# A change to a kernel

A Trainium2 kernel in Tile. Each change is traced through the code before it is run; then its result is given, and at the end why.

## The inputs

From the reference program:

~~~python
D_MODEL = 1024
BATCH = 1
SEQ = 1024
DEPTH = 1
GRID_W = 64
CTX_LEN = 256
HEAD_DIM = 64
N_Q_HEADS = 8
N_KV_HEADS = 2
GROUP = N_Q_HEADS // N_KV_HEADS
WINDOW = 128
BLOCK = 128
ROPE_THETA = 10000.0
N_FOURIER_GROUPS = 4
FOURIER_GROUP_CH = 128
FOURIER_W = N_FOURIER_GROUPS * FOURIER_GROUP_CH
Q_W = N_Q_HEADS * HEAD_DIM
KV_W = N_KV_HEADS * HEAD_DIM
IN_W = Q_W + 2 * KV_W + FOURIER_W + 2 * D_MODEL
D_FF = 2816
CONV_WIDTH = 3
EPS = 1e-6
NEG = -1e30
kernel_name = "hybrid_swa_fnet_convffn_dit_block"
_drawn_inputs = setup_inputs
def setup_inputs(seed: int = 0) -> dict:
    key = jax.random.key(seed)
    ks = jax.random.split(key, 19)
    f32 = jnp.float32
    D = D_MODEL
    def nrm(k, shape, s):
        return jax.random.normal(k, shape, f32) * s
    return {
        'x': nrm(ks[0], (BATCH, SEQ, D), 1.0),
        'c': nrm(ks[1], (BATCH, D), 1.0),
        'ctx': nrm(ks[2], (BATCH, CTX_LEN, D), 1.0),
        'c_ctx': nrm(ks[3], (D,), 1.0),
        'w_mod': nrm(ks[4], (DEPTH, D, 6 * D), 0.5 * D ** -0.5),
        'b_mod': nrm(ks[5], (DEPTH, 6 * D), 0.01),
        'g_pre1': 1.0 + nrm(ks[6], (DEPTH, D), 0.05),
        'g_post1': 1.0 + nrm(ks[7], (DEPTH, D), 0.05),
        'g_pre2': 1.0 + nrm(ks[8], (DEPTH, D), 0.05),
        'g_post2': 1.0 + nrm(ks[9], (DEPTH, D), 0.05),
        'w_in': nrm(ks[10], (DEPTH, D, IN_W), D ** -0.5),
        'sink': nrm(ks[11], (DEPTH, N_Q_HEADS), 0.5),
        'w_pa': nrm(ks[12], (DEPTH, Q_W, D), Q_W ** -0.5),
        'w_pf': nrm(ks[13], (DEPTH, FOURIER_W, D), FOURIER_W ** -0.5),
        'w_out': nrm(ks[14], (DEPTH, D, D), D ** -0.5),
        'w_up': nrm(ks[15], (DEPTH, D, 2 * D_FF), D ** -0.5),
        'conv_w': nrm(ks[16], (DEPTH, CONV_WIDTH, D_FF), CONV_WIDTH ** -0.5),
        'conv_b': nrm(ks[17], (DEPTH, D_FF), 0.01),
        'w_down': nrm(ks[18], (DEPTH, D_FF, D), D_FF ** -0.5),
    }
def setup_inputs(seed=0):
    import zlib
    import numpy as np
    out = dict(_drawn_inputs(seed))
    spreads = {}
    factors = {'b_mod': 3.678,
     'g_pre1': 3.364,
     'g_post1': 3.702,
     'g_pre2': 2.998,
     'g_post2': 3.798,
     'sink': 64.0,
     'conv_b': 28.297}
    for name, (base, spread) in spreads.items():
        noise = np.random.default_rng([zlib.crc32(name.encode()), seed]).standard_normal(out[name].shape)
        drawn = base * np.exp(spread * noise) if base else spread * noise
        out[name] = __import__('jax').numpy.asarray(drawn.astype(out[name].dtype))
    for name, factor in factors.items():
        out[name] = (out[name] * factor).astype(out[name].dtype)
    return out
~~~

## The kernel

This version passes the check below. Parts that the changes do not touch are left out, as marked.

~~~python
import math
from contextlib import ExitStack
import numpy as np
import concourse.bass as bass
import concourse.tile as tile
from concourse import mybir
from concourse._compat import with_exitstack
F = mybir.dt.float32
R = mybir.dt.float32r
AF = mybir.ActivationFunctionType
ALU = mybir.AluOpType
AX = mybir.AxisListType
P = 128
D = 1024
# ... lines 15 to 17 left out
KT = D // P
NH, NKV, HD, GRP = 8, 2, 64, 4
FF = 2816
# ... lines 21 to 30 left out
def block_kernel(ctx: ExitStack, tc: tile.TileContext, t: dict, out: bass.AP, dbg: dict):
    nc = tc.nc
    PSUM = bass.MemoryType.PSUM
    def pool(name, bufs=1, side=None, space=None):
# ... lines 35 to 39 left out
        return tc.alloc_tile_pool(name=name, bufs=bufs, reuse_waits="tile", **kw) if space != bass.MemoryType.DRAM else tc.alloc_tile_pool(name=name, bufs=bufs, space=space)
# ... lines 41 to 45 left out
    def s(name, dtype=F):
        return spool.tile([P, 512], dtype, tag="s", name=name, bufs=40)
    load = nc.sync.dma_start
    store = nc.sync.dma_start
    copy = nc.scalar.copy
    def tt(out, a, b, op, eng=None):
        return (eng or nc.vector).tensor_tensor(out=out, in0=a, in1=b, op=op)
    def add(out, a, b, eng=None):
        return tt(out, a, b, ALU.add, eng)
    def sub(out, a, b, eng=None):
        return tt(out, a, b, ALU.subtract, eng)
    def mul(out, a, b, eng=None):
        return tt(out, a, b, ALU.mult, eng)
    def split(hi, lo, src, lo_eng=None):
        copy(hi, src)
        sub(lo, src, fbits(hi), lo_eng)
    def mm3(ps, a, b, start, stop):
        (ah, al), (bh, bl) = a, b
        nc.tensor.matmul(ps, ah, bh, start=start, stop=False, skip_group_check=True)
        nc.tensor.matmul(ps, ah, bl, start=False, stop=False, skip_group_check=True)
        nc.tensor.matmul(ps, al, bh, start=False, stop=stop, skip_group_check=True)
    ident = const.tile([P, P], F, name="ident")
    load(out=ident, in_=t["ident"])
    ones = const.tile([P, P], F, name="ones")
    nc.vector.memset(ones, 1.0)
    vec = const.tile([P, VROWS], F, name="vec")
    sv = const.tile([P, 16], F, name="sv")
    ax = const.tile([P, 2, KT], F, name="ax")
    sx = const.tile([P, 2, KT], F, name="sx")
    a2 = const.tile([P, KT], F, name="a2")
    s2 = const.tile([P, KT], F, name="s2")
# ... lines 77 to 79 left out
    sga_d, sgf_d = dscr("sga_d", [D, S]), dscr("sgf_d", [D, S])
    mf_d = dscr("mf_d", [D, S])
    x1_d = dscr("x1_d", [S, D])
    gt_d = dscr("gt_d", [2, P, D])
    small = pool("small", 1, side="left")
    def tiny(name, n, bufs=4, dtype=F):
        return small.tile([P, n], dtype, tag=f"ty{n}", name=name, bufs=bufs)
    def rstd_of(parts, name, fill=None):
        v = tiny(f"v{name}", 1, 16)
        add(v, parts[:, 0:1], parts[:, 1:2])
        nc.vector.tensor_scalar(out=v, in0=v, scalar1=1.0 / D, scalar2=EPS, op0=ALU.mult, op1=ALU.add)
# ... lines 91 to 97 left out
        nc.vector.scalar_tensor_tensor(out=n1, in0=r, scalar=v, in1=r, op0=ALU.mult, op1=ALU.mult)
        nc.vector.tensor_scalar(out=n1, in0=n1, scalar1=-0.5, scalar2=1.5, op0=ALU.mult, op1=ALU.add)
        r2 = tiny(f"r2{name}", 1, 16)
        mul(r2, r, n1)
        return r2
    def rstd_steps(parts, name):
        v, sq, r, n1, r2 = (tiny(f"{n}{name}", 1, 16) for n in ("v", "sq", "r", "n1", "r2"))
        def one():
            add(v, parts[:, 0:1], parts[:, 1:2])
            nc.vector.tensor_scalar(out=v, in0=v, scalar1=1.0 / D, scalar2=EPS, op0=ALU.mult, op1=ALU.add)
            nc.scalar.activation(out=sq, in_=v, func=AF.Sqrt)
        def two():
            nc.vector.reciprocal(out=r, in_=sq)
            nc.vector.scalar_tensor_tensor(out=n1, in0=r, scalar=v, in1=r, op0=ALU.mult, op1=ALU.mult)
            nc.vector.tensor_scalar(out=n1, in0=n1, scalar1=-0.5, scalar2=1.5, op0=ALU.mult, op1=ALU.add)
            mul(r2, r, n1)
        return one, two, r2
    def transpose8(xn, psf, name):
        res = []
        for kh in range(2):
            pt = psf(f"pt{name}{kh}")
            for k in range(4):
                nc.tensor.transpose(pt[:, k * P:(k + 1) * P], xn[kh][:, k * P:(k + 1) * P], ident)
            res.append(pt)
        return res
    MOV = {"P1": "B11", "P2": "B21", "P3": "B22", "P4": "T4n", "P5": "T1", "P6": "T2", "P7": "T3"}
    OPS = ("B11", "B21", "T2", "T1", "T3", "T4n", "B22")
    def hb_tiles(hp, ops, n, ta="ha", tb="hb"):
        res = {}
        for o in ops:
            a = [hp.tile([P, 3, 512], R, tag=ta, name=f"{o}a{i}", bufs=n) for i in range(2)]
            b = [hp.tile([P, 1, 512], R, tag=tb, name=f"{o}b{i}", bufs=n) for i in range(2)]
            res[o] = list(zip(a, b))
        return res
    def hb_puts(hb, o, srcs, eng=None):
        for i, ks in ((0, slice(0, 3)), (1, slice(3, 4))):
            for c, src in srcs.items():
                split(*(x[i][:, :, c * P:(c + 1) * P] for x in hb[o]), src.rearrange("p (k n) -> p k n", k=4)[:, ks, :], eng)
    def hb_part(hb, o, cs, k0, k1, eng=None):
        for c, src in cs.items():
            for i, (a, b) in enumerate(((0, 3), (3, 4))):
                a, b = max(a, k0), min(b, k1)
                if a < b:
                    split(*(x[i][:, a - 3 * i:b - 3 * i, c * P:(c + 1) * P] for x in hb[o]),
                          src[:, a * P:b * P].rearrange("p (k n) -> p k n", n=P), eng)
    def moving(hb):
        return {o: [[a[:, 0, :], a[:, 1, :], a[:, 2, :], b[:, 0, :]] for a, b in hb[o]] for o in hb}
    START = [(j, p) for p in ("P1", "P2", "P5", "P6", "P7") for j in range(3)] + [(0, "P4"), (0, "P3")]
    STA = {"P1": "A11", "P2": "A12", "P3": "S4", "P4": "A22", "P5": "S1", "P6": "S2", "P7": "S3"}
    BANK = {"P1": "X", "P6": "X", "P7": "X", "P4": "X", "P5": "Y", "P3": "Y", "P2": "Z"}
    FIRST = {"P1", "P5", "P2"}
    def wino_items(n, start=()):
        items = list(start)
        for i in range(n + 1):
            for p in ("P1", "P2", "P4", "P3", "P6", "P5", "P7"):
                j = i - 1 if p in ("P4", "P3") else i
# ... lines 154 to 161 stand in the diff
            ld, _, nm, _, nk = pairs[j]
            parts = ld[p]
            w = nk * P
            if len(parts) == 1:
                st[j][STA[p]] = s(f"r{p}_{nm}")[:, :w]
                load(out=st[j][STA[p]], in_=parts[0])
                return
            if 2 * w <= 512:
                both = s(f"b{p}_{nm}", R)
                st[j][p] = both[:, :w], both[:, w:2 * w]
            else:
                st[j][p] = s(f"h{p}_{nm}", R)[:, :w], s(f"l{p}_{nm}", R)[:, :w]
            for x, src in zip(st[j][p], parts):
                load(out=fbits(x), in_=src)
        def do_load(j, keys=("A11", "A21", "A12", "A22")):
            ld, _, nm, _, nk = pairs[j]
            for k in keys:
                if k not in st[j]:
                    st[j][k] = s(f"{k}_{nm}")[:, :nk * P]
                    ld(k, st[j][k])
        def do_add(j, o):
            d, nm, w = st[j], pairs[j][2], pairs[j][4] * P
            if o in d:
# ... lines 185 to 200 stand in the diff
            nm, w = pairs[j][2], pairs[j][4] * P
            st[j][p] = (s(f"h{p}_{nm}", R)[:, :w], s(f"l{p}_{nm}", R)[:, :w])
            split(*st[j][p], st[j][STA[p]], eng)
            if not ready(j):
                rest(j)
        def rest(j):
            if "P1" in st[j] and "S3" in st[j]:
                do_add(j, "S2")
                if "P2" in st[j]:
                    do_add(j, "S4")
        def do_mm(j, p, ks=None):
            d, (_, _, nm, hb, nk) = st[j], pairs[j]
            b = BANK[p]
            if p in FIRST and not (ks and ks[0]):
                d[b] = psf(f"{b}_{nm}")
            hi, lo = d[p]
            bh, bl = hb[MOV[p]]
            for k in ks or range(nk):
                mm3(d[b], (hi[:, k * P:(k + 1) * P], lo[:, k * P:(k + 1) * P]), (bh[k], bl[k]),
                    p in FIRST and k == 0, k == nk - 1)
        def do_evac(j, p):
            d, ev, nm = st[j], pairs[j][1], pairs[j][2]
            if p in ("P1", "P6", "P7"):
                d["s" + p] = s(f"sn{p}_{nm}")
                copy(d["s" + p], d["X"])
            q = {"P2": (11, "Z", "sP1"), "P3": (12, "Y", "sP6"), "P4": (21, "X", None), "P7": (22, "Y", "sP7")}.get(p)
            return ev(q[0], d[q[1]], d.get(q[2])) if q else None
        def do_hi(j, p):
            if p in st[j] or ("half", p) in st[j]:
                return
            nm, w = pairs[j][2], pairs[j][4] * P
            st[j]["half", p] = (s(f"h{p}_{nm}", R)[:, :w], s(f"l{p}_{nm}", R)[:, :w])
            copy(st[j]["half", p][0], st[j][STA[p]])
        def do_lo(j, p):
            if p in st[j]:
                return
            st[j][p] = hi, lo = st[j].pop(("half", p))
            sub(lo, st[j][STA[p]], fbits(hi))
# ... lines 239 to 243 left out
        def flush(k):
            fns = due.pop(k, [])
            for fn in fns:
                for n, f in fn() or ():
                    if n:
                        at_item(k + n, f)
                    else:
                        fns.append(f)
        def ahead(k):
            for i in range(k + 1, min(k + 12, m)):
                j, p = items[i]
                if ready(j):
                    if i <= k + (9 if len(pairs[j][0][p]) == 1 else 6) and (j, p) not in seen["l"]:
# ... lines 257 to 261 left out
            for i in range(k + 1, min(k + 6, m)):
                j = items[i][0]
                if not ready(j) and j not in seen["a"]:
                    seen["a"].add(j)
                    do_add(j, "S1")
                    do_add(j, "S3")
                    rest(j)
            for n, fn in ((4, do_lo), (5, do_hi)):
                for i in range(k + 1, min(k + n, m)):
                    if fn is do_lo and ("half", items[i][1]) not in st[items[i][0]] and items[i][1] not in st[items[i][0]]:
                        do_hi(*items[i])
                    fn(*items[i])
        def run2(k0, k1):
            for k in range(k0, k1):
                for h in hooks.get(k, ()):
# ... lines 277 to 279 left out
                j, p = items[k]
                do_mm(j, p)
                d, ev, nm = st[j], pairs[j][1], pairs[j][2]
                if p in ("P1", "P6", "P7"):
                    d["s" + p] = s(f"sn{p}_{nm}")
                    copy(d["s" + p], d["X"])
                    if ready(j):
                        at_item(k + 1, lambda ev=ev, q={"P1": 11, "P6": 12, "P7": 22}[p], x=d["s" + p]: ev(q, None, x))
                q = {"P2": (11, "Z", "sP1"), "P3": (12, "Y", "sP6"), "P4": (21, "X", None), "P7": (22, "Y", "sP7")}.get(p)
# ... lines 289 to 292 left out
        m = len(items)
        def lead(k):
            for ahead, what in ((11, "l"), (5, "a"), (3, "c")):
                if 0 <= k + ahead < m:
                    j, p = items[k + ahead]
# ... lines 298 to 302 left out
                    elif j not in seen[what]:
# ... lines 304 to 306 left out
                        else:
                            do_add(j, "S1")
                            do_add(j, "S3")
                            rest(j)
        def main(k):
            do_mm(*items[k])
            with tc.high_priority(offset=300):
                post[k + 1] = do_evac(*items[k])
            after(k)
        def after(k):
            for fn in later.pop(k, ()):
                fn()
            if post.get(k):
                fn = post.pop(k)()
                if fn:
                    later.setdefault(k + 2, []).append(fn)
        def run(k0, k1):
            for k in range(k0, k1):
                for h in hooks.get(k, ()):
                    h()
                lead(k)
                if k >= 0:
                    main(k)
            if k1 == m:
                after(m)
        def mm(k, ks=None):
            do_mm(*items[k], ks)
        def evac(k, late=False):
            post[k + 1] = do_evac(*items[k])
            if not late:
                after(k)
        def evac2(k):
            do_evac(*items[k])
        if slots:
            return run2, ahead, flush, due, do_load, do_conv, do_add, mm, evac2, st
        return run, lead, main, do_load, do_conv, do_add, mm, evac, after, st
    psA = pool("psA", 1, space=PSUM)
    def ps(name):
        return psA.tile([P, 512], F, tag="ps", name=name, bufs=8)
    for r0 in range(0, VROWS, P):
        nr = min(P, VROWS - r0)
        vt = s(f"vt{r0}")
        load(out=vt[:nr, :P], in_=t["vecs"][r0:r0 + nr, :])
        pv = ps(f"pv{r0}")
        nc.tensor.transpose(pv[:, :nr], vt[:nr, :P], ident[:nr, :nr])
        copy(vec[:, r0:r0 + nr], pv[:, :nr])
    nc.scalar.activation(out=sv, in_=vec[:, VC:VC + 16], func=AF.Sigmoid)
    nc.scalar.activation(out=small.tile([P, 1], F, name="warm"), in_=sv[:, 0:1], func=AF.Sqrt, scale=0.0)
    mul(sv, sv, vec[:, VC:VC + 16])
    hbp = pool("hb1", 1, side="right")
    hb = hb_tiles(hbp, ("B11", "T1"), 4, "ga", "gb")
    misc = pool("miscW", 1, side="left")
    sv32 = misc.tile([P, KT, 32], F, name="sv32")
    nc.vector.memset(sv32, 0.0)
    nc.vector.tensor_copy(sv32[:, :, 0:2], sv.rearrange("p (c k) -> p k c", c=2))
    sel = misc.tile([P, 2], F, name="sel")
    nc.vector.tensor_reduce(out=sel, in_=ident.rearrange("p (g c) -> p c g", g=4)[:, 0:2, :], op=ALU.add, axis=AX.X)
    x_in = t["x"]
    w_mod = t["w_mod"]
    hraw = {}
    def wm_load(k, c0):
        wm = misc.tile([P, 512], F, tag="wm", name=f"wm{c0}_{k}", bufs=6)
        load(out=wm, in_=w_mod[k * P:(k + 1) * P, c0:c0 + 512])
        return wm
    xs, wms = {}, {}
    junk = misc.tile([P, 512], F, tag="junk", name="junk")
    def x_load(tk):
        xs[tk] = [s(f"x{tk}{i}") for i in range(2)]
        for i in range(2):
            load(out=xs[tk][i], in_=x_in[tk * P:(tk + 1) * P, i * 512:(i + 1) * 512])
    def wm_quarter(a, q, k):
        load(out=a.rearrange("p (w c) -> p w c", w=2),
             in_=w_mod[k * P:(k + 1) * P, :2 * D].rearrange("p (w c) -> p w c", w=2)[:, :, q * 256:(q + 1) * 256])
    def wm_stage(q):
        for k in range(KT):
            i = q % 2 * 8 + k
            if i == 15:
                a = misc.tile([P, 512], F, tag="wm", name=f"wm{q}", bufs=6)
            else:
                if i % 3 == 0:
                    st_.append(hbp.tile([P, 3, 512], F, tag="ha", name=f"ws{q}{i}", bufs=10))
                a = st_[-1][:, i % 3, :]
            wms[q, k] = a
            wm_quarter(a, q, k)
    st_ = []
    def x_square(tk):
        if tk % 2 == 0:
            xss[tk] = tiny(f"ss{tk}", 4, 16)
        ss = xss[tk - tk % 2]
        for i in range(2):
            nc.scalar.activation(out=junk, in_=xs[tk][i], func=AF.Square, accum_out=ss[:, tk % 2 * 2 + i:tk % 2 * 2 + i + 1])
    xss, xr_ = {}, {}
    def x_norm(tk, fill=()):
# ... lines 400 to 406 left out
        nc.vector.tensor_scalar(out=v, in0=v, scalar1=1.0 / D, scalar2=EPS, op0=ALU.mult, op1=ALU.add)
# ... lines 408 to 410 left out
        mul(n1, r, r)
        mul(n1, n1, v)
        between()
        nc.vector.tensor_scalar(out=n1, in0=n1, scalar1=-0.5, scalar2=1.5, op0=ALU.mult, op1=ALU.add)
        mul(r, r, n1)
        for t_ in range(2):
            xr_[tk + t_] = r[:, t_:t_ + 1]
        for f in fill:
            f()
    def x_scale(tk, h, eng):
        if eng is None:
            nc.scalar.activation(out=xs[tk][h], in_=xs[tk][h], func=AF.Identity, scale=xr_[tk])
        else:
            eng.tensor_scalar(out=xs[tk][h], in0=xs[tk][h], scalar1=xr_[tk], scalar2=1.0, op0=ALU.mult, op1=ALU.mult)
    def affine(out, src, kh, eng, ks):
        for k in ks:
            a, b = ax[:, 0, kh * 4 + k:kh * 4 + k + 1], sx[:, 0, kh * 4 + k:kh * 4 + k + 1]
            o, i = out[:, k * P:(k + 1) * P], src[:, k * P:(k + 1) * P]
            if eng is None:
                nc.scalar.activation(out=o, in_=i, func=AF.Identity, scale=a, bias=b)
            else:
                eng.tensor_scalar(out=o, in0=i, scalar1=a, scalar2=b, op0=ALU.mult, op1=ALU.add)
    def x_turn(tk):
        pt[tk] = transpose8(xs[tk], ps, f"x{tk}")
    pt = {}
# ... lines 436 to 448 stand in the diff
        for k in ks:
            g = k % 4 * 32
            nc.tensor.matmul(modp[q][g:g + 32, :], sv32[:, k, :], wms[q, k], start=k < 4, stop=k >= 4, skip_group_check=True)
    def mod_copy(q):
        rows = s(f"mc{q}")
        nc.vector.tensor_copy(rows, modp[q])
        modp[q] = rows
    def mod_turn(q):
        pm = ps(f"pm{q}")
        for i in range(4):
            nc.tensor.matmul(pm[:, 2 * i:2 * i + 2], modp[q][:, i * P:(i + 1) * P], sel, start=True, stop=True)
        modp[q] = pm
    def mod_vec(q):
        k0, ks = 2 * q, slice(2 * q, 2 * q + 2)
        for c in range(2):
            add(sx[:, c, ks], modp[q][:, c:4:2], vec[:, VSH1 + k0:VSH1 + k0 + 2])
            add(ax[:, c, ks], modp[q][:, 4 + c:8:2], vec[:, VSC1 + k0:VSC1 + k0 + 2])
            nc.vector.scalar_tensor_tensor(out=ax[:, c, ks], in0=ax[:, c, ks], scalar=1.0, in1=vec[:, VG1 + k0:VG1 + k0 + 2],
                                           op0=ALU.add, op1=ALU.mult)
    w_in = t["w_in"]
    ropet = [[misc.tile([P, 512], F, tag=f"rope{i}{h}", name=f"rope{i}{h}") for h in range(2)] for i in range(2)]
    def rope_load():
        for i in range(2):
            for h in range(2):
                load(out=ropet[i][h], in_=t["rope"][i, :, h * 512:(h + 1) * 512])
    SWAP = [(i + 16) % 32 for i in range(32)]
    def w_quads(w, c1, c2):
        def ld(key, q):
            c, kh = (c1, c2)[int(key[1]) - 1], int(key[2]) - 1
            load(out=q.rearrange("p (k c) -> p k c", k=4),
                 in_=w[kh * 512:(kh + 1) * 512, c:c + P].rearrange("(k p) c -> p k c", p=P))
        return ld
    def raw_evac(post, name):
        def ev(q, pst, sn):
            d = s(f"c{q}_{name}")
            if sn is None:
                copy(d, pst)
# ... lines 486 to 489 left out
    def rope_split(src, h, name, dst, r):
        sh = s(f"sh{name}")
        nc.vector.stream_shuffle(sh, src, SWAP)
        mul(sh, sh, ropet[1][h], nc.gpsimd)
        mul(src, src, ropet[0][h])
        add(src, src, sh, nc.gpsimd)
        def done():
            hi, lo = s(f"rh{name}", R), s(f"rl{name}", R)
            split(hi, lo, src)
            for d, part in zip(dst, (hi, lo)):
                store(out=d[r:r + P, h * 512:(h + 1) * 512], in_=fbits(part))
        return done
# ... lines 502 to 512 left out
            store(out=(sga_d, sgf_d)[m][j * P:(j + 1) * P, h * 512:(h + 1) * 512], in_=d)
        return post
    ft = {}
    def post_f(j):
        def post(m, h, d):
            ft[j + m, h] = d
        return post
    mov = moving(hb)
    def w_in_pair(c1, c2, post, nm):
        return (w_quads(w_in, c1, c2), raw_evac(post, nm), nm, mov, 4)
    def g_pair(j):
        return w_in_pair(GA0 + j * P, GF0 + j * P, post_g(j), f"g{j}")
    pairs = []
    for j in range(6):
        pairs.append(g_pair(j))
        if j == 2:
            pairs.append(w_in_pair(K0, V0, post_kv, "kv"))
        if j in (2, 4):
            pairs.append(w_in_pair(Q0 + (j - 2) * P, Q0 + (j - 1) * P, post_q(j - 2), f"q{j - 2}"))
    pairs += [w_in_pair(F0 + j * P, F0 + (j + 1) * P, post_f(j), f"f{j}") for j in (0, 2)]
    pairs += [g_pair(j) for j in (6, 7)]
    items = wino_items(len(pairs), START)
    hooks = {}
# ... lines 536 to 556 stand in the diff
            else:
                add(a2[:, ks], pc[:, :4], vec[:, VSC2 + h * 4:VSC2 + h * 4 + 4])
# ... lines 559 to 586 stand in the diff
        ss = tiny(f"css{i}", 2, 8)
        for h in range(2):
            load(out=xt[h], in_=t["ctx"][i * P:(i + 1) * P, h * 512:(h + 1) * 512])
            junk = s(f"jc{i}{h}")
            nc.scalar.activation(out=junk, in_=xt[h], func=AF.Square, accum_out=ss[:, h:h + 1])
        r = rstd_of(ss, f"c{i}")
        for h in range(2):
            nc.vector.tensor_scalar_mul(xt[h], xt[h], r)
        cxt[i] = xt
    def ctx_turn(i):
        for kh, pt in enumerate(transpose8(cxt[i], ps, f"c{i}")):
            for k in range(4):
                kk = kh * 4 + k
                if i == 0 and k % 2 == 0:
                    hcr[kk // 2] = s(f"hcr{kk // 2}")
                o = (kk % 2) * L + i * P
                o, a, b = hcr[kk // 2][:, o:o + P], ax[:, 1, kk:kk + 1], sx[:, 1, kk:kk + 1]
                if kh == 0:
                    nc.scalar.activation(out=o, in_=pt[:, k * P:(k + 1) * P], func=AF.Identity, scale=a, bias=b)
                else:
                    nc.vector.tensor_scalar(out=o, in0=pt[:, k * P:(k + 1) * P], scalar1=a, scalar2=b, op0=ALU.mult, op1=ALU.add)
    def ctx_split():
# ... lines 609 to 615 left out
    def fold_group(g):
# ... lines 617 to 622 left out
        sub(tu[:, g:g + 1], pt_[:, o:o + 1], pt_[:, o + 1:o + 2])
        sub(tu2[:, g:g + 1], pt_[:, o + 2:o + 3], pt_[:, o + 3:o + 4])
# ... lines 625 to 627 left out
        sub(fo[:, 1:], f0[:, 1:], f1[:, :0:-1], nc.gpsimd)
# ... lines 629 to 631 left out
        for w, src in enumerate((fe, fo)):
            d = s(f"fd{g}{w}")
            for e, op in enumerate((add, sub) if w == 0 else (sub, add)):
# ... lines 635 to 639 left out
            fold[g].append(d)
    NI = len(items)
    where = {it: k for k, it in enumerate(items)}
    NP = len(pairs)
    for g in range(4):
        at(where[NP - 4 + g // 2, "P3"] + 2 + g % 2, lambda g=g: fold_group(g))
    at(NI - 14, lambda: ctx_norm(0))
    at(NI - 13, lambda: ctx_norm(1))
    at(NI - 10, lambda: ctx_turn(0))
    at(NI - 8, lambda: ctx_turn(1))
    at(NI - 6, ctx_split)
    vT, dtr = [], {}
    def late_loads(i):
        if i == 0:
            c128.append(s("c128"))
            load(out=c128[0][:, :2 * P], in_=t["dftc"])
            alt.append(s("alt"))
            load(out=alt[0], in_=t["alt"].to_broadcast([P, 512]))
        elif i == 1:
            for j in range(4):
                wkv[j] = s(f"wkv{j}")
                load(out=wkv[j].rearrange("p (k c) -> p k c", k=2),
                     in_=w_in[j * 256:(j + 1) * 256, K0:K0 + 256].rearrange("(k p) c -> p k c", p=P))
        elif i == 2:
            for j in range(4):
                wr = wkv[j]
                wkv[j] = (s(f"wkvh{j}", R), s(f"wkvl{j}", R))
                split(*wkv[j], wr)
        elif i == 3:
            for h in range(2):
                vT.append(s(f"vT{h}"))
                load(out=vT[h], in_=v_d[:, h * 512:(h + 1) * 512])
        else:
            for j in range(2):
                dtr[0, j] = s(f"dt0{j}")
                load(out=dtr[0, j], in_=t["dft"][0, j * P:(j + 1) * P, :])
# ... lines 676 to 682 stand in the diff
        wm_stage(0)
        wm_stage(1)
        for j in range(3):
            pre(j, ("A11",))
        wm_stage(2)
        wm_stage(3)
        x_load(4)
        x_load(5)
        pre(0, ("A12",))
        x_load(6)
        x_load(7)
        pre(1, ("A12",))
        pre(2, ("A12",))
        for j in range(3):
            pre(j, ("A21", "A22"))
        rope_load()
        hb.update(hb_tiles(hbp, [o for o in OPS if o not in hb], 10))
        mov.update(moving(hb))
        for tk in range(2):
            x_square(tk)
        x_norm(0)
        for tk in range(2, 4):
            x_square(tk)
        for tk in range(2):
            for i in range(2):
                x_scale(tk, i, nc.vector)
        x_turn(0)
        x_turn(1)
        x_norm(2)
        mod_rows(0, range(4))
        for tk in range(2, 4):
            for i in range(2):
                x_scale(tk, i, nc.vector)
        x_raw(0)
        x_raw(1)
        x_turn(2)
        x_turn(3)
        x_raw(2)
        x_raw(3)
        mod_rows(0, range(4, 8))
# ... lines 723 to 755 stand in the diff
                nc.tensor.transpose(p_[:, k * P:(k + 1) * P], xs[tk][kh][:, k * P:(k + 1) * P], ident)
# ... lines 757 to 854 stand in the diff
            lead(k)
            evac(k)
        for k in range(15, 17):
            lead(k)
            mm(k)
            evac(k)
    run(17, NI - 5)
    with tc.manual_schedule():
        lead(NI - 5)
        lead(NI - 4)
        mm(NI - 5)
        evac(NI - 5)
        for i in range(3, 5):
            late_loads(i)
        late_loads(2)
        mm(NI - 4)
        mm(NI - 3)
        evac(NI - 3)
        pkv = [ps(f"pkv{m}") for m in range(2)]
        for j in range(4):
            wh, wl = wkv[j]
            for k in range(2):
# ... lines 877 to 881 left out
        ptu = ps("ptu")
# ... lines 883 to 886 left out
        misc.release()
        hbp.release()
        mid = pool("mid", 1, side="right")
        miscA = pool("miscA", 1, side="left")
        def m2(name, dtype=F):
            return mid.tile([P, 512], dtype, tag="m", name=name, bufs=28)
        def mp(name, w, dtype=F):
            return mid.tile([P, 640], dtype, tag="p", name=name, bufs=12)[:, :w]
        def m4(name, dtype=F):
            return mid.tile([P, 1024], dtype, tag="l", name=name, bufs=6)
# ... lines 897 to 906 left out
        for kv in range(NKV):
            kt_ = m4(f"kst{kv}", R)
            load(out=fbits(kt_[0:64, :]), in_=kh_d[kv * 64:(kv + 1) * 64, :])
            load(out=fbits(kt_[64:128, :]), in_=kl_d[kv * 64:(kv + 1) * 64, :])
            kst.append(kt_)
        mask = miscA.tile([P, 1152], F, tag="mask", name="mask")
        load(out=mask, in_=t["mask"])
        snk = miscA.tile([P, NH], F, tag="snk", name="snk")
        load(out=snk, in_=t["sink"].to_broadcast([P, NH]))
# ... lines 916 to 919 left out
        copy(vcT[:, :L], pkv[1][:, :L])
# ... lines 921 to 923 left out
        for kv in range(NKV):
            load(out=fbits(kc[0:64, kv * L:(kv + 1) * L]), in_=fbits(kcs[kv * 64:(kv + 1) * 64, :L]))
            load(out=fbits(kc[64:128, kv * L:(kv + 1) * L]), in_=fbits(kcs[kv * 64:(kv + 1) * 64, L:]))
        for j in range(2):
            dtr[1, j] = s(f"dt1{j}")
            load(out=dtr[1, j], in_=t["dft"][1, j * P:(j + 1) * P, :])
        nsnk = miscA.tile([P, NH], F, tag="nsnk", name="nsnk")
        nc.vector.tensor_scalar_mul(nsnk, snk, -1.0)
        after(NI - 2)
        evac(NI - 2)
        after(NI - 1)
        evac(NI - 1)
        after(NI)
        psA.release()
    psB = pool("psB", 1, space=PSUM)
    def ps1(name, tag="ps", bufs=2):
        return psB.tile([P, 512], F, tag=tag, name=name, bufs=bufs)
    vst = {}
    def v_stack(i, src):
        pv = ps1(f"pvs{i}", "pt")
# ... lines 944 to 948 left out
        copy(hi[:, :, 0, :], pvv)
        sub(hi[:, :, 1, :], pvv, fbits(hi[:, :, 0, :]))
# ... lines 951 to 953 left out
    def dft_chan(g):
        chan[g] = []
        for w in range(2):
            pa_ = ps1(f"pab{g}{w}", "pt")
# ... lines 958 to 961 left out
            chan[g].append((hi, lo))
    pqs = {}
    def dft_pos(g, wide=False):
        if wide:
            pp = psB.tile([P, 1024], F, tag="ss", name=f"ppq{g}", bufs=2)
# ... lines 967 to 974 left out
    def dft_out(g):
# ... lines 976 to 978 left out
        for w, e in ((0, 0), (1, 1)):
            cs = slice(e * 256, e * 256 + 256)
            m = 4 + 4 * w + g
            nc.vector.scalar_tensor_tensor(out=tmp[:, cs], in0=alt[:, :256], scalar=tuo[:, m:m + 1], in1=pq[w][:, cs], op0=ALU.mult, op1=ALU.add)
        sub(o0[:, 0::2], tmp[:, :256], pq[1][:, :256])
        sub(o0[:, 1::2], pq[0][:, 256:], tmp[:, 256:])
# ... lines 985 to 1001 left out
    class Unit:
# ... lines 1003 to 1040 left out
        def turn(self, j):
            pp = ps1(f"pp{self.nm}{j}", "pt")
            for g in range(GRP):
                nc.tensor.transpose(pp[:, g * P:(g + 1) * P], self.pt[g][:, j * P:(j + 1) * P], ident)
            self.parts[j] = (m2(f"ph{self.nm}{j}", R), m2(f"pl{self.nm}{j}", R))
            split(*self.parts[j], pp)
# ... lines 1047 to 1054 left out
        def fold(self):
# ... lines 1056 to 1058 left out
            c0 = (self.b % 4) * P
# ... lines 1060 to 1065 left out
        load(out=raw.rearrange("p (k c) -> p k c", k=4), in_=w[:, j * P:(j + 1) * P].rearrange("(k p) c -> p k c", p=P))
        return raw
    def merge_w(w, j, nm, eng=nc.gpsimd, raw=None):
# ... lines 1069 to 1226 left out
    def ps(name):
        return psC.tile([P, 512], F, tag="ps", name=name, bufs=8)
# ... lines 1229 to 1239 left out
        load(out=raw, in_=t["w_out"][k * P:(k + 1) * P, h * 512:(h + 1) * 512])
        if h == 0:
            if k == 0:
                w0 = [hbl.tile([P, 3, 512], R, tag="ha", name=f"w0a{i}", bufs=4)[:, j, :] for i in range(4) for j in range(3)]
                w0s.extend(w0 + [hbl.tile([P, 1, 512], R, tag="hb", name=f"w0b{i}", bufs=4)[:, 0, :] for i in range(4)])
# ... lines 1245 to 1256 left out
    yp, ry, pt = {}, {}, {}
    for h in range(2):
        load(out=G1[h], in_=gt_d[0, :, h * 512:(h + 1) * 512])
    def y_mm(tk, h, ks=range(KT)):
# ... lines 1261 to 1274 left out
    def y_norm(tk, n, fill=()):
# ... lines 1276 to 1303 left out
        eng.tensor_scalar(out=zn[tk, h], in0=xr[tk][h], scalar1=ry[tk, 1], scalar2=1.0, op0=ALU.mult, op1=ALU.mult)
    def y_turn(tk):
        pt[tk] = transpose8([zn[tk, h] for h in range(2)], ps, f"z{tk}")
        for kh in range(2):
            h2[tk, kh] = s(f"h2{tk}{kh}")
    def y_affine(tk, kks, eng):
        for kk in kks:
            kh, c = kk // 4, slice(kk % 4 * P, kk % 4 * P + P)
# ... lines 1312 to 1316 left out
    for tk in range(NT):
# ... lines 1318 to 1325 left out
    CH = [(0, HF % 3)] + [(c, 3) for c in range(HF % 3, HF, 3)]
# ... lines 1327 to 1348 left out
    def up_pair(i, f):
        gt = {}
        def finish():
# ... lines 1352 to 1356 left out
            def conv():
                nc.vector.scalar_tensor_tensor(out=tb, in0=u[:, 0:1024], scalar=cw[0], in1=tb, op0=ALU.mult, op1=ALU.add)
                nc.vector.scalar_tensor_tensor(out=tb, in0=u[:, 2:1026], scalar=cw[2], in1=tb, op0=ALU.mult, op1=ALU.add)
# ... lines 1360 to 1387 left out
    def d_load(c, kh, n):
        k0, nk = CH[c]
# ... lines 1390 to 1396 left out
    def d_place(c, o):
        slot = (c * 7 + OPS.index(o)) % 9
        parts = []
        for i in range(2):
            if slot < 7:
                hp, n = (hbl, 4) if slot < 2 else (hbp, 10)
                a = hp.tile([P, 3, 512], R, tag="ha", name=f"d{o}{c}{i}", bufs=n)
                parts.append([a[:, k, :] for k in range(3)])
            else:
                hp, n = (hbl, 4) if slot == 7 and i == 0 else (hbp, 10)
                parts.append([hp.tile([P, 1, 512], R, tag="hb", name=f"d{o}{c}{i}{k}", bufs=n)[:, 0, :] for k in range(3)])
# ... lines 1408 to 1419 left out
        def diff(d, a, b, k, eng=None):
# ... lines 1421 to 1463 left out
    def down_pair(c, m):
        last = c == len(CH) - 1
        ld = {p: [d[m] for d in g_d[c, p]] for p in STA}
        half = set()
# ... lines 1468 to 1501 left out
    hb = hb_tiles(hbl, ("B11", "B21"), 4)
    mov = moving(hb)
    START = [(j, p) for p, n in (("P1", 3), ("P2", 2), ("P5", 3), ("P6", 3), ("P7", 3)) for j in range(n)] + [(0, "P4"), (0, "P3"), (1, "P4")]
    pairs = [(w_quads(t["w_up"], f * P, FF + f * P), up_pair(i, f), f"u{f}", mov, 4)
# ... lines 1506 to 1510 left out
    items = wino_items(len(pairs), START)
    pos = {it: k for k, it in enumerate(items)}
    hooks = {}
# ... lines 1514 to 1524 left out
    run, ahead, flush, due, pre, conv, sums, mm, evac, st = wino(pairs, items, ps, hooks, True)
    with tc.manual_schedule():
        for tk in range(NT):
# ... lines 1528 to 1565 left out
        hbp = pool("hb2", 1, side="right")
        hb.update(hb_tiles(hbp, OPS[2:], 10))
        mov.update(moving(hb))
        def t1(c, eng=None):
            sub(h2[c, 0], h2[c + 4, 0], h2[c, 0], eng)
        def t2(c, eng=None):
# ... lines 1572 to 1688 left out
def _tables():
    f32 = np.float32
    half = HD // 2
# ... lines 1692 to 1695 left out
    ar, ac = (row[:, None] * inv).astype(f32), (col[:, None] * inv).astype(f32)
# ... lines 1697 to 1709 left out
    pc = 2 * np.pi * ((c[:, None] * c[None, :]) % P) / P
# ... lines 1711 to 1722 left out
def _arrays(a):
# ... lines 1724 to 1728 left out
    rows = np.stack([b[2], a["g_post1"].reshape(D), b[5], a["g_post2"].reshape(D)])
# ... lines 1730 to 1748 left out
~~~

## The check

Each version is built for the chip and then run in the instruction-level simulator with its race detector on. The run must end, and the outputs must be finite and agree with the reference within bounds. A version can fail by a data race, a semaphore race, a deadlock, NaN or inf, wrong values, a read of memory that it has not written, or a refusal by the build. The simulator fills memory that was never written with NaN and refuses most reads of bytes that still belong to an earlier tile. Tile gives a tile its slot at its first write; tiles of one tag take their slots in the order in which the code first writes them, while other ready work may be reordered; a deadlock over slots is found when the kernel is built. The race detector takes semaphore waits and drains, with what follows from them, as order. Queue order serves between TensorE's matmuls and transposes, except in the row-tile case below; on another engine it does not order a compute instruction's write after an earlier compute instruction's read, whatever the distance. It also counts as data races, when nothing orders them, two engines on one PSUM bank and 32-partition quadrant, reads included; two matmuls from different row tiles of one tiling mode into one bank and quadrant; and two Pool instructions in which different Q7 cores both read or both write the same 16 partitions, the cores being counted from each operand's start partition. A wait on an engine's compute instruction covers its earlier compute instructions. Most reads of SBUF or PSUM bytes last written under another tensor's name are refused, padding included.

## Change 1, to the kernel above

~~~diff
--- before.py
+++ after.py
@@ -154,8 +154,9 @@
                 if 0 <= j < n and (j, p) not in items:
                     items.append((j, p))
         return items
-    def wino(pairs, items, psf, hooks, slots=False):
+    def wino(pairs, items, psf, hooks, slots=False, seng=None):
         st = [dict() for _ in pairs]
+        seng = seng or nc.gpsimd
         def ready(j):
             return isinstance(pairs[j][0], dict)
         def do_fetch(j, p):
@@ -185,16 +186,16 @@
                 return
             if o == "S1":
                 d[o] = s(f"{o}_{nm}")[:, :w]
-                add(d[o], d["A21"], d["A22"], nc.gpsimd)
+                add(d[o], d["A21"], d["A22"], seng)
             elif o == "S3":
                 d[o] = d["A21"]
-                sub(d[o], d["A11"], d["A21"], nc.gpsimd)
+                sub(d[o], d["A11"], d["A21"], seng)
             elif o == "S2":
                 d[o] = d["A11"]
-                sub(d[o], d["S1"], d["A11"], nc.gpsimd)
+                sub(d[o], d["S1"], d["A11"], seng)
             else:
                 d[o] = d["A12"]
-                sub(d[o], d["A12"], d["S2"], nc.gpsimd)
+                sub(d[o], d["A12"], d["S2"], seng)
         def do_conv(j, p, eng=None):
             if p in st[j]:
                 return
@@ -436,13 +437,15 @@
     def x_raw(tk):
         hraw[tk, 1] = s(f"hr{tk}1")
         copy(hraw[tk, 1], pt[tk][1])
-    def x_first(tk, ks=range(4), kh=0):
+    def x_first(tk, ks=range(4), kh=0, eng=None):
         if ks[0] == 0:
             hraw[tk, kh] = s(f"hr{tk}{kh}")
-        affine(hraw[tk, kh], pt[tk][kh], kh, nc.vector if (tk + kh) % 2 else None, ks)
+        affine(hraw[tk, kh], pt[tk][kh], kh, eng, ks)
     def x_second(tk, ks, eng):
         affine(hraw[tk, 1], hraw[tk, 1], 1, eng, ks)
     modp = {}
+    sel0 = misc.tile([P, P], F, name="sel0")
+    nc.vector.tensor_scalar_mul(sel0, ones, sel[:, 0:1])
     def mod_rows(q, ks):
         if ks[0] == 0:
             modp[q] = ps(f"mr{q}")
@@ -536,21 +539,21 @@
     def at(k, *fns):
         hooks.setdefault(k, []).extend(fns)
     def gate_rows(i, h):
-        def done(acc):
+        def done(rows):
             pg = ps(f"pg{i}{h}")
-            nc.tensor.matmul(pg, ones, acc, start=True, stop=True)
+            nc.tensor.matmul(pg, sel0, rows, start=True, stop=True)
             bt, gp = s(f"bt{i}{h}"), s(f"gp{i}{h}")
             load(out=bt, in_=t["rows"][2 * i:2 * i + 1, h * 512:(h + 1) * 512].to_broadcast([P, 512]))
             load(out=gp, in_=t["rows"][2 * i + 1:2 * i + 2, h * 512:(h + 1) * 512].to_broadcast([P, 512]))
             add(bt, pg, bt)
-            mul(bt, bt, gp, nc.gpsimd)
+            mul(bt, bt, gp)
             store(out=gt_d[i, :, h * 512:(h + 1) * 512], in_=bt)
         return done
     def col_vec(w, h):
-        def done(acc):
+        def done(rows):
             pc = ps(f"pc{w}{h}")
             for k in range(4):
-                nc.tensor.matmul(pc[:, k:k + 1], acc[:, k * P:(k + 1) * P], ones[:, 0:1], start=True, stop=True)
+                nc.tensor.matmul(pc[:, k:k + 1], rows[:, k * P:(k + 1) * P], sel[:, 0:1], start=True, stop=True)
             ks = slice(h * 4, h * 4 + 4)
             if w == 0:
                 add(s2[:, ks], pc[:, :4], vec[:, VSH2 + h * 4:VSH2 + h * 4 + 4])
@@ -559,28 +562,38 @@
                 nc.vector.scalar_tensor_tensor(out=a2[:, ks], in0=a2[:, ks], scalar=1.0, in1=vec[:, VG2 + h * 4:VG2 + h * 4 + 4],
                                                op0=ALU.add, op1=ALU.mult)
         return done
-    groups = []
-    for h in range(2):
-        for c0, done in ((2 * D, gate_rows(0, h)), (3 * D, col_vec(0, h)), (4 * D, col_vec(1, h)), (5 * D, gate_rows(1, h))):
-            groups.append((c0 + h * 512, done))
-    wmt, accs = {}, {}
-    def adaln_load(i):
-        g, k = divmod(i, KT)
-        wmt[i] = wm_load(k, groups[g][0])
-    def adaln_step(i):
-        g, k = divmod(i, KT)
-        if k == 0:
-            accs[g] = s(f"acc{g}")
-            nc.vector.tensor_scalar_mul(accs[g], wmt[i], sv[:, k:k + 1])
-        else:
-            nc.vector.scalar_tensor_tensor(out=accs[g], in0=wmt[i], scalar=sv[:, k:k + 1], in1=accs[g], op0=ALU.mult, op1=ALU.add)
-    def a0(i):
-        return 17 + i * 7 // 8
-    for i in range(8 * KT):
-        at(a0(i), lambda i=i: adaln_load(i))
-        at(a0(i) + 4, lambda i=i: adaln_step(i))
-        if i % KT == KT - 1:
-            at(a0(i) + 7, lambda g=i // KT: groups[g][1](accs[g]))
+    groups = [((c0 * 2 + h) * 512, done) for c0, f in ((2, lambda h: gate_rows(0, h)), (3, lambda h: col_vec(0, h)),
+                                                       (4, lambda h: col_vec(1, h)), (5, lambda h: gate_rows(1, h)))
+              for h, done in ((h, f(h)) for h in range(2))]
+    wmt, rowp = {}, {}
+    def ada_load(g, ks, spare=True):
+        for k in ks:
+            if k < 6 and spare:
+                if k % 3 == 0:
+                    st_.append(hbp.tile([P, 3, 512], F, tag="ha", name=f"wa{g}{k}", bufs=10))
+                wmt[g, k] = st_[-1][:, k % 3, :]
+                load(out=wmt[g, k], in_=w_mod[k * P:(k + 1) * P, groups[g][0]:groups[g][0] + 512])
+            else:
+                wmt[g, k] = wm_load(k, groups[g][0])
+    def ada_rows(g, half):
+        if half == 0:
+            rowp[g] = ps(f"ar{g}")
+        for k in range(half * 4, half * 4 + 4):
+            o = k % 4 * 32
+            nc.tensor.matmul(rowp[g][o:o + 32, :], sv32[:, k, :], wmt[g, k], start=k < 4, stop=k >= 4, skip_group_check=True)
+    def ada_copy(g):
+        rows = s(f"ac{g}")
+        copy(rows, rowp[g])
+        rowp[g] = rows
+    def ada_done(g):
+        groups[g][1](rowp[g])
+    for g in (6, 7):
+        k0 = 20 + (g - 6) * 10
+        for k in range(KT):
+            at(k0 + k, lambda g=g, k=k: ada_load(g, (k,), False))
+        at(k0 + 8, lambda g=g: ada_rows(g, 0))
+        at(k0 + 12, lambda g=g: (ada_rows(g, 1), ada_copy(g)))
+        at(k0 + 15, lambda g=g: ada_done(g))
     hcr, hc, cxt, wkv = {}, {}, {}, {}
     def ctx_norm(i):
         xt = [s(f"cx{i}{h}") for h in range(2)]
@@ -676,7 +689,7 @@
     c128, alt = [], []
     for i, k in enumerate((14, 11)):
         at(NI - k, lambda i=i: late_loads(i))
-    run, lead, main, pre, conv, sums, mm, evac, after, st = wino(pairs, items, ps, hooks)
+    run, lead, main, pre, conv, sums, mm, evac, after, st = wino(pairs, items, ps, hooks, seng=nc.vector)
     with tc.manual_schedule():
         for tk in range(4):
             x_load(tk)
@@ -723,33 +736,47 @@
         mod_copy(0)
         mod_turn(0)
         mod_vec(0)
-        for c in (0, 1, 2, 3):
-            x_first(c, (0, 1))
+        def alt_(i):
+            return nc.vector if i % 2 else None
+        for c in range(4):
+            x_first(c, (0, 1), 0, alt_(c))
         hb_part(hb, "B11", {c: hraw[c, 0] for c in (0, 2, 1, 3)}, 0, 2)
         mod_rows(1, range(8))
+        ada_load(0, range(KT))
+        conv(0, "P1")
+        mm(0, range(2))
         mod_copy(1)
+        conv(1, "P1")
         mod_turn(1)
         mod_vec(1)
         for tk in range(4):
-            x_first(tk, (2, 3))
-        conv(0, "P1")
-        mm(0, range(2))
-        conv(1, "P1")
+            x_first(tk, (2, 3), 0, alt_(tk))
+        mm(1, range(2))
+        conv(2, "P1")
         hb_part(hb, "B11", {c: hraw[c, 0] for c in (0, 2, 1, 3)}, 2, 4)
-        conv(2, "P1")
-        mm(1, range(2))
         mm(2, range(2))
+        mod_rows(2, range(8))
+        ada_load(1, range(KT))
         mm(0, range(2, 4))
-        mod_rows(2, range(8))
         mod_copy(2)
+        mod_turn(2)
         mm(1, range(2, 4))
-        mod_turn(2)
         mod_vec(2)
+        engs = (nc.vector, None, None, nc.vector)
+        b21 = {c: hraw[c, 1] for c in (0, 1, 3, 2)}
+        for c in range(4):
+            x_second(c, (0, 1), engs[c])
         mod_rows(3, range(4))
         mm(2, range(2, 4))
         mod_rows(3, range(4, 8))
+        ada_load(2, range(KT))
+        hb_part(hb, "B21", b21, 0, 2)
+        conv(0, "P2")
         mod_copy(3)
         mod_turn(3)
+        x_square(4)
+        x_square(5)
+        mod_vec(3)
         def turn(tk, kh):
             p_ = ps(f"ptx{tk}{kh}")
             for k in range(4):
@@ -757,98 +784,107 @@
             pt.setdefault(tk, {})[kh] = p_
         def t1(c, eng=None):
             sub(hraw[c, 0], hraw[c + 4, 0], hraw[c, 0], eng)
-        engs = (nc.vector, None, nc.gpsimd, nc.vector)
-        b21 = {c: hraw[c, 1] for c in (0, 3, 1, 2)}
-        for c in range(4):
-            x_second(c, (0, 1), engs[c])
-        mod_vec(3)
-        hb_part(hb, "B21", b21, 0, 2, nc.gpsimd)
         for c in range(4):
             x_second(c, (2, 3), engs[c])
-        x_square(4)
-        x_square(5)
-        conv(0, "P2")
+        hb_part(hb, "B21", b21, 2, 4)
+        mm(3)
         x_norm(4)
         for tk in (4, 5):
             x_scale(tk, 0, nc.vector)
-        mm(3, range(2))
+        conv(1, "P2")
+        x_square(6)
+        x_square(7)
         for tk in (4, 5):
             turn(tk, 0)
-        x_square(6)
-        conv(1, "P2")
-        x_square(7)
+        conv(2, "P2")
+        mm(4)
         x_norm(6)
         for tk in (6, 7):
             x_scale(tk, 0, nc.vector)
-        hb_part(hb, "B21", b21, 2, 4)
-        for tk in (4, 5):
-            x_scale(tk, 1, nc.gpsimd)
-        conv(2, "P2")
-        mm(4, range(2))
-        for tk in (4, 5):
-            x_first(tk, range(4))
-        mm(3, range(2, 4))
+        ada_rows(0, 0)
         for tk in (6, 7):
             turn(tk, 0)
-        mm(4, range(2, 4))
-        t1(0, nc.gpsimd)
-        t1(1, nc.gpsimd)
+        mm(5)
+        ada_rows(0, 1)
+        for tk in range(4, 8):
+            x_first(tk, range(4), 0, alt_(tk // 2 + 1))
+        for c in range(4):
+            t1(c)
         sums(0, "S1")
-        for tk in (6, 7):
-            x_first(tk, range(4))
-        mm(5)
+        hb_puts(hb, "T1", {c: hraw[c, 0] for c in range(4)})
+        conv(0, "P5")
+        ada_copy(0)
+        ada_load(3, range(KT))
+        for tk in range(4, 8):
+            x_scale(tk, 1, None)
+        ada_rows(1, 0)
         for tk in (4, 5):
             turn(tk, 1)
+        ada_rows(1, 1)
+        ada_done(0)
         for tk in (6, 7):
-            x_scale(tk, 1, nc.gpsimd)
-        hb_puts(hb, "T1", {c: hraw[c, 0] for c in range(2)})
-        t1(2)
-        t1(3)
-        conv(0, "P5")
-        hb_puts(hb, "T1", {c: hraw[c, 0] for c in range(2, 4)})
+            turn(tk, 1)
+        mm(6)
         for j in range(1, 3):
             sums(j, "S1")
+            conv(j, "P5")
+        ada_copy(1)
+        ada_load(4, range(KT))
         for j in range(3):
             evac(j)
         for j in range(3, 6):
             evac(j, True)
-        for tk in (4, 5):
+        for tk in range(4, 8):
             x_first(tk, range(4), 1)
-        conv(1, "P5")
-        mm(6)
-        for tk in (6, 7):
-            turn(tk, 1)
-        conv(2, "P5")
-        for j in range(7, 9):
-            mm(j)
-        for tk in (6, 7):
-            x_first(tk, range(4), 1)
+        mm(7)
+        ada_rows(2, 0)
         for j in range(3):
             sums(j, "S3")
             sums(j, "S2")
+        conv(0, "P6")
+        mm(8)
+        ada_rows(2, 1)
+        ada_done(1)
         for c in range(4):
             sub(hraw[c, 0], hraw[c + 4, 1], hraw[c, 0])
-        for j in range(3):
-            conv(j, "P6")
         hb_puts(hb, "T2", {c: hraw[c, 0] for c in range(4)})
-        for j in range(9, 12):
-            mm(j)
-        for c in range(4):
-            sub(hraw[c + 4, 0], hraw[c + 4, 1], hraw[c + 4, 0], nc.gpsimd)
+        ada_copy(2)
+        ada_load(5, range(KT))
+        ada_rows(3, 0)
+        ada_rows(3, 1)
+        ada_done(2)
+        ada_copy(3)
+        conv(1, "P6")
+        conv(2, "P6")
+        mm(9)
+        ada_rows(4, 0)
+        ada_done(3)
         for j in range(4, 7):
             after(j)
         evac(9)
+        for c in range(4):
+            sub(hraw[c + 4, 0], hraw[c + 4, 1], hraw[c + 4, 0])
+        mm(10)
+        ada_rows(4, 1)
+        ada_copy(4)
         hb_puts(hb, "T3", {c: hraw[c + 4, 0] for c in range(4)})
+        mm(11)
+        ada_rows(5, 0)
+        ada_done(4)
         for j in range(3):
             conv(j, "P7")
         evac(10)
         evac(11)
         for c in range(4):
-            sub(hraw[c, 0], hraw[c, 1], hraw[c, 0], nc.gpsimd)
+            sub(hraw[c, 0], hraw[c, 1], hraw[c, 0])
         for k in range(-12, 12):
             lead(k)
-        for j in range(12, 15):
-            mm(j)
+        mm(12)
+        ada_rows(5, 1)
+        ada_copy(5)
+        mm(13)
+        mm(14)
+        ada_done(5)
         hb_puts(hb, "T4n", {c: hraw[c, 0] for c in range(4)})
         hb_puts(hb, "B22", {c: hraw[c + 4, 1] for c in range(4)})
         for k in range(12, 15):
~~~

### Trace

1. Hunks in order.
 - `wino` gains `seng`. The S1, S2 and S3/S4 sums take it, and the first call passes `nc.vector`. The tiles stay in tag `s`.
 - `x_first` takes an engine. `sel0` [P,P] F is added to `misc`.
 - `gate_rows`/`col_vec` take rows in place of an accumulator, using `sel0` and `sel[:, 0:1]`. One `mul` moves to Vector.
 - The adaLN accumulation on Vector becomes matmuls: `ada_load` (tags `ha`, bufs 10, and `wm`, bufs 6), `ada_rows` (tag `ps`, bufs 8), `ada_copy` (tag `s`, ScalarE) and `ada_done`. Groups 6 and 7 stay in hooks.
 - The prelude under `tc.manual_schedule()` is reordered, with groups 0 to 5 placed in it.

2. Values of the new path. `sel` sums `ident` viewed as (g c), g=4, c=32, so `sel[p, c]` is 1 where p%32 == c.
 `ada_rows` writes partitions o..o+31 with o = k%4*32. k and k+4 share a strip, with `start=k < 4` and `stop=k >= 4`. Row o+0 holds the sum for the first vector over k = o/32 and o/32+4.
 `sel0 = ones * sel[:, 0:1]` therefore adds rows 0, 32, 64 and 96 into every output partition, which is what `gate_rows` needs. `col_vec` uses `sel[:, 0:1]` as moving operand, with the rows transposed by the matmul.
 `groups` gives (c0*2+h)*512: 2048, 2560, 3072, 3584, 4096, 4608, 5120, 5632, the same columns as before. Values close.

3. Who writes what is newly read? `sel0` reads `ones` (memset) and `sel` (reduce), both written above it. `ac{g}` is a full 128-partition copy, and the four strips fill all 128 rows of `ar{g}`. `x_second` for ks (0,1) reads `ax` columns 4,5, written by `mod_vec(2)`; for (2,3) columns 6,7, by `mod_vec(3)`, now placed between the two. These close.

4. Does tag `ha` (10 slots) run out? Staging takes tiles at i = 0,3,6,9,12, five per two quarters, ten in all.
 After `mod_rows(1)` five are free; `ada_load(0)` takes 2, leaving 3. `mod_rows(2)` frees 2; `ada_load(1)` takes 2, leaving 3. `mod_rows(3)` frees 3; `ada_load(2)` and B21 take 4, leaving 2.
 Rows 0 frees 2 for load 3; rows 1 frees 2 for load 4; rows 2 brings 4 free, taken by T2 and load 5. Rows 3 and 4 free 4, and T3 takes 2. Rows 5 frees 2, and T4n with B22 take the last 4. It fits exactly.
 Tag `wm`: wm3 plus two groups is 5; wm3 goes at `mod_rows(3)`, and load 2 makes 6. Each later load follows the rows that free two. It fits.

5. Groups 6 and 7 load eight `wm` tiles with 6 slots. Load 6 at hook 26 waits for `ada_rows(6, 0)` at hook 28, which reads only k 0 to 3. These hooks run in `run(17, NI - 5)`, outside the manual block, where other ready work may pass. This closes.

6. Tag `ps`, 8 slots, one bank each. In the old order: X0-X2, Z0, two turns, Z1 made 7; `x_first` freed two; two more turns made 7; `x_first` freed two; Z2 and `turn(4,1)`, `turn(5,1)` made 8. `evac(3..5)` and `x_first` followed before mm(6). Later X0-X2, ptx61, ptx71 and Y0-Y2 again made 8. The old order never exceeds 8.

7. The new order up to mm(2): pt heads 4, mr1 and X0 make 6. mr1 goes, pm1 comes and goes, the heads go, and X1, X2 bring 3. mr2, pm2, mr3 and pm3 each come and go. At mm(3) Z0 makes 4, `turn(4,0)` and `turn(5,0)` make 6, mm(4) Z1 makes 7, `ada_rows(0, 0)` makes 8. Then comes
 `for tk in (6, 7): turn(tk, 0)`
 before any `x_first(4..)`. ptx60 is a ninth tile. Can it be freed by another engine? `x_first(4)` runs on Vector (`alt_(3)`), needs only `turn(4,0)`, and its `hr40` has no unwritten `s` tile ahead that needs TensorE. In per-engine order this one can move, though in strict code order it cannot. ptx70 and Z2 follow in the same way from `x_first(5)` and `x_first(6)`.

8. The next crowding. After `x_first(4..7)` and `ada_copy(0)` the live banks are X0, X1, X2, Z0, Z1, Z2: 6. X must stay, since `BANK` gives P6, P7 and P4 the same accumulator. Z stays until `evac(3..5)`.
 `ada_rows(1, 0)` writes ar1: 7. `turn(4, 1)`: 8. `turn(5, 1)` is the ninth, and TensorE has `ada_rows(1, 1)` only after it.

9. Who could free a bank for ptx51, with each engine kept in code order?
 - ar1 is freed by `ada_copy(1)`, which reads the result of `ada_rows(1, 1)`, queued behind `turn(5, 1)`.
 - ptx41 is freed by `x_first(4, range(4), 1)`, whose `eng=None` puts it on ScalarE, after `ada_copy(1)` in code.
 - Z0 is freed by `evac(3)`, which takes `sP1`, written by `copy(d["s" + p], d["X"])` in `evac(0)`, a ScalarE copy after `ada_copy(1)` in code.
 - X0-X2 wait for P6, P7 and P4, later TensorE work.
 Every route passes `ada_copy(1)` on ScalarE, which waits for TensorE, which waits for the bank. That is a cycle.

10. Could reordering escape it? Moving `ada_rows(1, 1)` and `ada_copy(1)` ahead of `turn(5, 1)` would free ar1. That requires leaving code order on TensorE inside `with tc.manual_schedule():`. The block's name and the hand interleaving point to kept order, but its definition is not printed, so some doubt remains. Hoisting only the `sn` copies does not help, since `s("ac1")` is first written before `sn` within tag `s`.

11. The pressure continues: `ada_done(0)` wants pg00, `turn(6,1)` and `turn(7,1)` two more, and mm(6) Y0, all before the `evac` calls. This agrees with step 9.

12. Other places. S sums on Vector have two SBUF operands from partition 0, so they are legal. `mul(bt, bt, gp)` on Vector is legal. `x_scale(tk, 1, None)` uses a [P,1] scale on ScalarE, which is legal. The column strips of `ar{g}` lie in different quadrants, each a full-K matmul, so no two row tiles share a bank. No race appears.

13. Ranking: the nine live PSUM tiles at `turn(6, 0)` stall strict code order, and the cycle at `turn(5, 1)` stalls even per-engine order. No wrong value or unwritten read was found. The forecast is a deadlock over the `ps` slots found at the build, with the remaining doubt resting on how much the manual block may reorder.

Verdict before the run: it deadlocks (chance of passing: 22 in 100).

### Result

The version deadlocked.

~~~text
DeadlockException: Deadlock detected!
Tile ptx51_799 (needed by I-800, InstMatmult from kernel.py::783) is waiting for a slot of tag 'ps' of pool 'psA' (bufs=8); all of that tag's slots are held by X_g0_415, X_g1_447, X_g2_474, Z_g0_616, Z_g1_666, Z_g2_708, ar1_789, ptx41_794.
If the tiles on a line above must be live at the same time, raise bufs= for their tag or give some of them another tag.
  line 1781, in kernel: with tile.TileContext(nc, schedule_with_timeline_sim=True) as tc:
~~~

## Trying a fix

Steps 8 and 9 found this: the message's eight holders are X0-X2, Z0-Z2, `ar1` and `ptx41`, with `ptx51` the ninth of 8. The repair releases Z before `ada_rows(1, 0)`; the evacuations need nothing computed later.

~~~diff
--- before.py
+++ after.py
@@ -818,4 +818,8 @@
         for tk in range(4, 8):
             x_scale(tk, 1, None)
+        for j in range(3):
+            evac(j)
+        for j in range(3, 6):
+            evac(j, True)
         ada_rows(1, 0)
         for tk in (4, 5):
@@ -831,8 +835,4 @@
         ada_copy(1)
         ada_load(4, range(KT))
-        for j in range(3):
-            evac(j)
-        for j in range(3, 6):
-            evac(j, True)
         for tk in range(4, 8):
             x_first(tk, range(4), 1)
~~~

With Z released, X0-X2, `ar1`, `ptx41`, `ptx51`, `pg00` and `ptx61` make eight; `pg00` goes through the Vector add, so `ptx71` fits, and `ada_copy(1)` then makes room for Y0. Tag `s` reaches about 38 of 40 at the moved copies, before the odd halves of x are freed. Later, three X, three Y and two temporaries make exactly eight. Left-out allocations and other untested parts of the change remain the risk. Chance of passing: 72 in 100.

The patched version passed the check.

The run confirms that the moved `evac` calls clear the deadlock; it does not test the count for tag `s`, and the patched version was not run on a chip. The patch cures the fault and keeps the whole change. Releasing Z before `ada_rows(1, 0)` is earlier than needed: before `turn(5, 1)` is early enough. What the evacuations need rests partly on left-out lines of `raw_evac`. The P1 copies now precede the splits of `conv(1, "P5")` and `conv(2, "P5")` on ScalarE.

## Why change 1 failed

A tile waits for a free slot of its tag, so in a block under `tc.manual_schedule()` some held slot has to be released without help from work that the waiting engine has queued behind the wait. The slot rule comes from the check's text; the count comes from the code and the message. Before the change no adaLN bank was open at `turn(4, 1)` and `turn(5, 1)`, and the two turns filled the eight slots exactly.

On a chip. The build stops while the instructions are being ordered, so no program exists and nothing reaches a chip.

The trace in hindsight. The forecast was right. Steps 8 and 9 decided it: their eight holders match the message's list exactly.

Step 7 counts "ptx60 is a ninth tile" correctly. The build got past that point, which fits the step's own per-engine reading: `x_first(4)` on Vector could free its bank. Step 13's "stall strict code order" was conditional and did not occur. The patched version leaves that crowding in place and still passes.

Step 10's open door, whether the manual block lets TensorE pass `turn(5, 1)`, rested on an unprinted definition; the result settles that it did not here. Its remark that hoisting the `sn` copies alone does not help does not apply to the patched version, where the calls themselves move, so that the `sn` tiles are also first written before `ac1`.

To carry over. When a hand-ordered block gains tiles of a tag or is reordered, count the live tiles of the tag at each first write, and, where the count passes `bufs`, check that some release of a held slot does not depend on an instruction that the same engine has queued behind the waiting one.
